# A change to a kernel

A Trainium2 kernel in raw Bass. Each change is traced through the code before it is run; then its result is given, and at the end why.

## The inputs

From the reference program:

~~~python
D_MODEL = 1024
BATCH = 1
SEQ = 256
DEPTH = 4
N_MIXERS = 3
GRID_W = 64
D_FF = 2816
NORM_EPS = 1e-6
HG_HEADS = 8
HG_DK = D_MODEL // HG_HEADS
HG_DV = D_MODEL // HG_HEADS
HG_CHUNK = 16
NA_HEADS = 16
NA_HEAD_DIM = D_MODEL // NA_HEADS
NA_WIN_R = 8
NA_WIN_C = 16
MLA_HEADS = 16
MLA_Q_LORA = 768
MLA_KV_LORA = 256
MLA_NOPE = 64
MLA_ROPE = 32
MLA_V = 64
ROPE_THETA = 10000.0
Q_BLOCK = 128
N_A = (DEPTH + 2) // 3
N_B = (DEPTH + 1) // 3
N_C = DEPTH // 3
NEG_INF = -1e30
DEPTH_2 = 2
HEAD_DIM = 64
CONV_CH = 256
CONV_K = 31
SC_CH = 256
SC_K = 3
SWA_Q_HEADS = 4
SWA_KV_HEADS = 2
WINDOW = 128
BLOCK = 128
FOX_HEADS = 4
N_BUCKETS = 32
MAX_DISTANCE = 128
N_BRANCH = 4
EPS = 1e-6
NEG_INF_2 = -1e30
SWA_COLS = (SWA_Q_HEADS + 2 * SWA_KV_HEADS) * HEAD_DIM
FOX_COLS = 3 * FOX_HEADS * HEAD_DIM + FOX_HEADS
SPLITS = tuple(int(s) for s in np.cumsum(_SIZES)[:-1])
IN_COLS = int(sum(_SIZES))
_drawn_inputs = setup_inputs
def setup_inputs(seed=0):
    out = dict(first_inputs(seed))
    for name, value in second_inputs(seed + 1).items():
        if name != "x":
            out[name + "_2"] = value
    return out
def setup_inputs(seed=0):
    import zlib
    import numpy as np
    out = dict(_drawn_inputs(seed))
    spreads = {}
    factors = {'na_q_norm': 8.0,
     'na_k_norm': 8.0,
     'mla_q_a_norm': 8.0,
     'mla_kv_a_norm': 8.0,
     'mla_q_norm': 8.0,
     'mla_k_norm': 8.0,
     'conf_dw_b_2': 4.549,
     'conf_ln_g_2': 45.752,
     'conf_ln_b_2': 113.125,
     'swa_q_norm_2': 50.442,
     'swa_k_norm_2': 56.626,
     'swa_sink_2': 200.0,
     'fox_q_norm_2': 54.164,
     'fox_k_norm_2': 58.955,
     'ffn2_norm_2': 12.257,
     'rel_bias_2': 49.096,
     'ffn1_norm_2': 8.0,
     'b_forget_2': 28.056,
     'mix_norm_2': 2.68}
    for name, (base, spread) in spreads.items():
        noise = np.random.default_rng([zlib.crc32(name.encode()), seed]).standard_normal(out[name].shape)
        drawn = base * np.exp(spread * noise) if base else spread * noise
        out[name] = __import__('jax').numpy.asarray(drawn.astype(out[name].dtype))
    for name, factor in factors.items():
        out[name] = (out[name] * factor).astype(out[name].dtype)
    return out
~~~

## The kernel

This version passes the check below. Parts that the changes do not touch are left out, as marked.

~~~python
from contextlib import ExitStack
import numpy as np
import concourse.bass as bass
from concourse import mybir
F32 = mybir.dt.float32
F32R = mybir.dt.float32r
BF16 = mybir.dt.bfloat16
U8 = mybir.dt.uint8
ACT = mybir.ActivationFunctionType
ALU = mybir.AluOpType
AX_X = mybir.AxisListType.X
P = 128
T = 256
TT = T // P
D = 1024
KC = D // P
# ... lines 17 to 23 left out
SPARE = 2
TILES = 16
SLAB = TILES * P
NEG = -1e30
HG_HEADS = 8
HG_LAYERS = (0, 3)
HALVES = (1, 2, 4, 8, 16, 32, 64)
GROUP = HG_HEADS // 2
# ... lines 32 to 37 left out
NA_DIM = 64
GRID_W = 64
# ... lines 40 to 43 left out
MLA_KV = 256
NOPE = 64
# ... lines 46 to 51 stand in the diff
MAX_DISTANCE = 128
LAYERS_1 = 4
# ... lines 54 to 58 left out
    at, out = 0, []
    for kind in MIXERS:
# ... lines 61 to 63 left out
        at = ffn2 + FFN_SLABS
        out.append((ffn1, mix, ffn2))
    return out, at
STAGES, SLABS = plan()
def gate_sigmoids():
    done, out = 0, []
    for kind in MIXERS:
# ... lines 71 to 77 left out
PARAMS = {}
def _params():
    at = 0
# ... lines 81 to 93 left out
CONSTS = {}
# ... lines 95 to 102 stand in the diff
    return at
# ... lines 104 to 110 stand in the diff
        return self[sem]
    def now(self, sem):
        return self.get(sem, 0)
def build(nc, W, PRM, CST, START, RPB, XIN, OUT, TOE_ROWS, TOE):
    ctx = ExitStack()
    with ctx:
        def sb(name, shape, dt=F32):
            return ctx.enter_context(nc.sbuf_tensor(name, shape, dt))
        def sem(name):
            return ctx.enter_context(nc.semaphore(name))
        raw = sb("raw", [P, RAW, SLAB])
        high = sb("high", [P, HIGH, SLAB], F32R)
        low = sb("low", [P, LOW, SLAB], F32R)
# ... lines 124 to 129 stand in the diff
        gs = sb("gs", [P, 2, T])
        sg = sb("sg", [P, 2, T])
        ends = sb("ends", [P, 2 * KC, T], F32R)
# ... lines 133 to 135 left out
        rstd = sb("rstd", [P, T])
        rstdT = sb("rstdT", [P, TT])
        var = sb("var", [P, 2, T])
        guess = sb("guess", [P, 2, T])
        newt = sb("newt", [P, 2 * T])
# ... lines 141 to 143 left out
        oml = sb("oml", [P, 2, HG_HEADS])
        noml = sb("noml", [P, 2, HG_HEADS])
        lbt = sb("lbt", [P, 6 * HG_HEADS])
# ... lines 147 to 152 stand in the diff
        gates, ups = wide[:, 0:2], wide[:, 2:4]
# ... lines 154 to 171 left out
        toe_loaded = sem("toe_loaded")
# ... lines 173 to 178 stand in the diff
        lb_max = sem("lb_max")
# ... lines 180 to 183 left out
        evac = sem("evac")
# ... lines 185 to 188 left out
        root_ready = sem("root_ready")
# ... lines 190 to 193 left out
        guess_ready = sem("guess_ready")
        rstd_ready = sem("rstd_ready")
        norm_ready = sem("norm_ready")
# ... lines 197 to 218 left out
        log_ready = sem("log_ready")
        rot_done = sem("rot_done")
        stored = sem("stored")
        def par(name, i=0, n=1, p=P):
            a, _ = PARAMS[name]
            return prm[0:p, a + i:a + i + n]
        def con(name, i=0, n=None, p=P):
            a, w = CONSTS[name]
            return cst[0:p, a + i:a + i + (w if n is None else n)]
        ident = con("ident")
        ones = con("ones")
        def region(at, n=1):
            return work[:, at * KC * T:(at + n) * KC * T]
# ... lines 232 to 259 left out
        hg_o, hg_sq = act3(0), act3(3)
# ... lines 261 to 265 left out
        squares_at = {"na": [bits(8, 2), bits(8, 3)], "branches": [bits(3, 0), bits(3, 1)]}
# ... lines 267 to 272 left out
        ml_krr, ml_sqr, ml_krot = act3(4)[:, 0, :], act3(4)[:, 1:5, :], act3(4)[:, 5, :]
        ml_rkv, ml_rq = act3(4)[:, 6, :], act3(4)[:, 7, :]
        ml_sqk, ml_qg = act3(0)[:, 0, :], act3(1)[:, 0:4, :]
        ml_v = region(6).rearrange("p (a n) -> p a n", a=TT)
        ml_sqn = act3(7)
        br_q, br_k = act3(0)[:, 0:4, :], act3(0)[:, 4:8, :]
        br_v = region(1)[:, 0:TT * 3 * P].rearrange("p (a n) -> p a n", a=TT)
        br_conv = region(1)[:, 768:1280].rearrange("p (a t) -> p a t", a=2)
        br_sq = region(1)[:, 1280:1792].rearrange("p (a t) -> p a t", a=2)
        UPAD, SPAD = CONV_K - 1, SC_K - 1
# ... lines 283 to 289 stand in the diff
        buffers["branches"] = [bits(9, j) for j in range(4)], [bits(3, 1), br_sq]
        br_sc = bits(3, 0)
# ... lines 292 to 298 stand in the diff
            half = SLAB // 2
# ... lines 300 to 307 left out
            def neighbourhood_bias(n):
# ... lines 309 to 312 left out
                sp.dma_start(na_b[rr * GRID_W:(rr + 1) * GRID_W, :, tt, key_row, :], src).then_inc(bias_loaded, 16)
            sp.dma_start(prm[:, :], PRM).then_inc(params_loaded, 16)
            sp.dma_start(x[:, :, :], XIN).then_inc(x_loaded, 16)
            sp.dma_start(raw[:, 0, 0:half], W[0][:, 0:half]).then_inc(first_half, 16)
            sp.dma_start(raw[:, 0, half:SLAB], W[0][:, half:SLAB]).then_inc(slab_loaded[0], 16)
            sp.dma_start(raw[:, 1, :], W[1]).then_inc(slab_loaded[1], 16)
            sp.dma_start(cst[:, :], CST).then_inc(consts_loaded, 16)
# ... lines 320 to 343 left out
        def _(pe):
# ... lines 345 to 431 left out
            def project_tokens(s, n_slabs, cols, k_per_slab):
                out = [bank() for _ in range(TT)]
                k = 0
                for j in range(n_slabs):
                    slab_in(s + j)
                    ks = list(range(k, min(k + k_per_slab, KC)))
                    for i, kk in enumerate(ks):
                        for tt in range(TT):
                            tok = slice(tt * P, (tt + 1) * P)
# ... lines 441 to 552 left out
            def hg(s):
# ... lines 554 to 579 left out
                def level(n, g):
                    half = HALVES[n]
# ... lines 582 to 612 left out
                def output_sums(g):
                    b = stat_bank()
                    for j in range(2):
# ... lines 616 to 622 stand in the diff
                def out_product(s, part, u):
                    if u == 0:
                        slab_in(s)
                    chunks(bank(), s, lambda k: mixed(GROUP * part + k), k_chunks=GROUP, first=8 * u).then_inc(slab_done if u else mid_done, 1)
# ... lines 627 to 637 left out
                def output_spread(q):
                    pe.wait_ge(root_ready, c.up(root_ready))
# ... lines 640 to 645 stand in the diff
                    project(s + 6 + n)
# ... lines 647 to 671 left out
                pe.wait_ge(mix_ready, c.up(mix_ready, GROUP))
# ... lines 673 to 688 left out
            def head_sums(kind, j, b):
# ... lines 690 to 704 stand in the diff
                for j in range(4):
                    spread(q, [(2 * j + i, acc[j][:, i, :]) for i in range(2)])
            def na(s):
# ... lines 708 to 727 left out
                pe.wait_ge(norm_ready, normed + 4)
# ... lines 729 to 734 left out
                pe.wait_ge(norm_ready, c.up(norm_ready, 8))
# ... lines 736 to 740 left out
                pe.wait_ge(ot_ready, ot_base + NA_HEADS // 2)
# ... lines 742 to 750 stand in the diff
                c.up(mix_ready, 9 + 2)
                c.up(norm_ready, 1 + 4 + 2 + 2)
                def up(s):
                    project(s, mixed, k_chunks=6)
                def keys_and_values(s):
                    slab_in(s)
                    for u in range(2):
                        chunks(bank(), s, lambda k: mixed(6 + k), k_chunks=2, first=8 * u).then_inc(mid_done, 1)
                        b = bank()
                        for tt in range(TT):
                            tok = slice(tt * P, (tt + 1) * P)
# ... lines 762 to 768 left out
                        last = nc.tensor.matmul(b[:, i, :], con("rot"), src, start=True, stop=True)
                    last.then_inc(rot_done, 1)
                def key_sums():
                    q, b = n_stat[0] % 2, stat_bank()
# ... lines 773 to 791 stand in the diff
                project(s + 2)
                pe.wait_ge(sq_ready, c.up(sq_ready))
                stats([(ones, ml_sq[:, 6 + i, :]) for i in range(2)])
# ... lines 795 to 798 left out
                pe.wait_ge(norm_ready, norms + 1)
# ... lines 800 to 813 left out
                pe.wait_ge(root_ready, c.up(root_ready))
# ... lines 815 to 818 left out
                for g in range(2):
                    pe.wait_ge(norm_ready, norms + 1 + g + 1)
# ... lines 821 to 828 left out
                ropes = bank()
# ... lines 830 to 955 left out
            def br_scores(h, tt):
                tok = slice(tt * P, (tt + 1) * P)
# ... lines 958 to 966 stand in the diff
                return br_v[:, kt, P + (h - SWA_HEADS) * 64:P + (h - SWA_HEADS) * 64 + 64]
            pe.wait_ge(zeros_ready, 1)
            ot_base = 0
            for layer, kind in enumerate(MIXERS):
                s1, sm, s2 = STAGES[layer]
# ... lines 972 to 976 left out
        def _(act):
# ... lines 978 to 984 left out
            def root(width, rows=P):
                tables("natural_log_exp_and_others")
                q = n_stat[0] % 2
                n_stat[0] += 1
                act.wait_ge(var_ready, c.up(var_ready))
                nc.scalar.activation(guess[0:rows, q, 0:width], var[0:rows, q, 0:width], ACT.Ln).then_inc(act_step, 1)
                act.wait_ge(act_step, c.up(act_step))
                nc.scalar.activation(guess[0:rows, q, 0:width], guess[0:rows, q, 0:width], ACT.Exp, scale=-0.5).then_inc(guess_ready, 1)
# ... lines 993 to 1080 left out
            def hg(s, which, gain):
# ... lines 1082 to 1094 left out
                def keys(n, g):
                    act.wait_ge(tree_ready, b_grown + GROWN[n - 1, g])
                    part = slice(g * GROUP, (g + 1) * GROUP)
# ... lines 1098 to 1147 left out
                for n in range(3, 7):
# ... lines 1149 to 1154 left out
                        output_highs(0)
# ... lines 1156 to 1168 stand in the diff
                c.up(tree_ready, len(GROWN))
# ... lines 1170 to 1176 left out
            def na(s, gain):
# ... lines 1178 to 1180 left out
                for j in range(8):
# ... lines 1182 to 1192 stand in the diff
                step = attention(NA_HEADS, "na", -1.0)
# ... lines 1194 to 1199 left out
            def mla(s, gain):
                def latents(*ks):
                    act.wait_ge(evac, c.up(evac))
                    square(ml_sq[:, ks[0]:ks[0] + 2, :], ml_c[:, ks[0]:ks[0] + 2, :])
                    for k in ks:
                        name, at = ("mla_kva", k - 6) if k >= 6 else ("mla_qa", k)
                        nc.scalar.activation(oh[:, k, :], ml_c[:, k, :], ACT.Identity, scale=par(name, at)).then_inc(ot_high, 1)
# ... lines 1207 to 1223 left out
                for j in range(2):
# ... lines 1225 to 1229 left out
                    if j == 0:
# ... lines 1231 to 1237 stand in the diff
                evacuated_square(ml_sqn[:, 2:4, :], ml_qn[:, 2:4, :])
# ... lines 1239 to 1245 stand in the diff
                evacuated_square(ml_sqn[:, 6:8, :], ml_qn[:, 6:8, :])
                ahead(s + 12)
# ... lines 1248 to 1254 stand in the diff
            def branches(s, gain, l):
# ... lines 1256 to 1259 left out
                for j in range(4):
                    src = (br_q[:, 0:2, :], br_k[:, 0:2, :], br_q[:, 2:4, :], br_k[:, 2:4, :])[j]
                    ahead(s + j)
# ... lines 1263 to 1274 stand in the diff
                sigmoid(sg[:, :, :], gs[:, :, :])
# ... lines 1276 to 1363 left out
            half = SLAB // 2
# ... lines 1365 to 1372 left out
            for layer, kind in enumerate(MIXERS):
                s1, sm, s2 = STAGES[layer]
# ... lines 1375 to 1387 left out
        def _(dve):
# ... lines 1389 to 1392 left out
            def link(ins):
                ins.then_inc(vec_step, 1)
                dve.wait_ge(vec_step, c.up(vec_step))
            def own(ins, signal):
                ins.then_inc(signal, 1)
                dve.wait_ge(signal, c.up(signal))
            def product(s=None):
                n = n_prod[0]
                n_prod[0] += 1
                if s is None:
                    dve.wait_ge(mid_done, c.up(mid_done))
                else:
                    dve.wait_ge(slab_done, s + 1)
                return prod[n % 2]
            def low_of(s, i=None):
                dve.wait_ge(high_ready, s + 1 if i is None else i * TURN + (s + 1))
                v.tensor_tensor(low[:, s % LOW, :], raw[:, s % RAW, :], high[:, s % HIGH, :].bitcast(F32),
                                ALU.subtract).then_inc(low_ready, 1)
# ... lines 1411 to 1415 left out
            def half_low(s, part, signal):
                if s >= LOW:
                    dve.wait_ge(slab_done, s + 1 - LOW)
                cols = slice(part * SLAB // 2, (part + 1) * SLAB // 2)
                v.tensor_tensor(low[:, s % LOW, cols], raw[:, s % RAW, cols], high[:, s % HIGH, cols].bitcast(F32),
                                ALU.subtract).then_inc(signal, 1)
            def variance(width, n, factor=1.0, rows=P):
                q = n_stat[0] % 2
                n_stat[0] += 1
                dve.wait_ge(stat_done, c.up(stat_done))
                v.tensor_scalar(var[0:rows, q, 0:width], stat[q][0:rows, :, :].rearrange("p a t -> p (a t)")[:, 0:width],
                                factor / n, factor * EPS, ALU.mult, ALU.add).then_inc(var_ready, 1)
                c.up(var_ready)
                return q
            def inverse_root(q, width, out=None, signal=None, rows=P):
                dve.wait_ge(guess_ready, c.up(guess_ready))
                y, w, t = guess[0:rows, q, 0:width], var[0:rows, q, 0:width], newt[0:rows, 0:width]
                out = y if out is None else out
                link(v.scalar_tensor_tensor(t, y, -0.5, y, ALU.mult, ALU.mult))
# ... lines 1435 to 1440 stand in the diff
                                       ALU.mult, ALU.subtract).then_inc(xg_ready, 1)
            def split(src, at, n, signal, out=None):
# ... lines 1443 to 1445 left out
            def low_part(chunk, gain):
                dve.wait_ge(xh_ready, c.up(xh_ready))
                v.scalar_tensor_tensor(xl[:, chunk, :], x[:, chunk, :], par(gain, chunk), xh[:, chunk, :].bitcast(F32),
                                       ALU.mult, ALU.subtract).then_inc(xg_ready, 1)
            def token_norm(s, low_early=False):
# ... lines 1451 to 1456 left out
                v.tensor_tensor(sqsum, x_squares[:, 0, :], x_squares[:, 1, :], ALU.add).then_inc(sum_ready, 1)
# ... lines 1458 to 1497 left out
            def ffn(s0, gain, low_early, between=None):
# ... lines 1499 to 1555 left out
                for j in range(4):
# ... lines 1557 to 1561 left out
                    ins = v.scalar_tensor_tensor(pair, acc[j][:, :, :], 0.5, pair, ALU.mult, ALU.add)
# ... lines 1563 to 1572 left out
            def attention(heads, kind, bias=None):
                probs, _ = buffers[kind]
                pairs = heads // 2
                def largest(h):
# ... lines 1577 to 1581 left out
                    for tt in range(TT):
                        added = bias(h, tt)
                        rows = b[:, tt, :].rearrange("p (r k) -> p r k", k=added.shape[-1])
# ... lines 1585 to 1610 left out
            def hg(s, which, gain):
# ... lines 1612 to 1633 left out
                def grow(n, g):
                    half = HALVES[n]
# ... lines 1636 to 1647 left out
                def taken(n, g):
                    half = HALVES[n]
                    nb = half_size // (2 * half)
                    pairs = pairs_of[g]
                    if half < HALVES[-1]:
# ... lines 1653 to 1659 left out
                        last.then_inc(vec_step, 1)
                        c.up(vec_step)
                        total[g] = new
                    if n == 0:
                        dve.wait_ge(copied, b_copied + COPIES["own", g])
# ... lines 1665 to 1676 left out
                def gated_outputs(g):
                    n = TREE_STEP["out", g]
                    dve.wait_ge(vec_step, c.now(vec_step))
                    for i in range(2):
                        b = 2 * g + i
                        dve.wait_ge(sq_ready, c.up(sq_ready))
                        last = v.scalar_tensor_tensor(hg_o[:, 2 * b:2 * b + 2, :], acc[2 * (n % 2) + i][:, :, :],
# ... lines 1684 to 1690 stand in the diff
                        dve.wait_ge(spread_done, c.up(spread_done))
# ... lines 1692 to 1694 left out
                def remainders(g):
                    for pair in (slice(2 * b, 2 * b + 2) for b in (2 * g, 2 * g + 1)):
                        dve.wait_ge(ot_high, c.up(ot_high))
                        v.tensor_tensor(ol[:, pair, :], hg_o[:, pair, :], oh[:, pair, :].bitcast(F32), ALU.subtract).then_inc(mix_ready, 2)
# ... lines 1699 to 1740 left out
                grow(3, 1)
# ... lines 1742 to 1748 stand in the diff
                output_root(q)
# ... lines 1750 to 1762 left out
                lows(s + 19)
# ... lines 1764 to 1770 stand in the diff
                remainders(1)
# ... lines 1772 to 1776 left out
            def na(s, gain):
                token_norm(s)
                def pair(out, m):
                    return out[:, 2 * m:2 * m + 2, :]
# ... lines 1781 to 1798 stand in the diff
                dve.wait_ge(bias_masked, NA_HEADS)
# ... lines 1800 to 1809 left out
            def mla(s, gain):
                def evacuated(out, bank, row):
                    own(v.tensor_tensor(out, bank[:, :, :], over(row, 2), ALU.mult), evac)
                def latent_lows(*ks):
                    for k in ks:
                        name, at = ("mla_kva", k - 6) if k >= 6 else ("mla_qa", k)
                        dve.wait_ge(ot_high, c.up(ot_high))
                        v.scalar_tensor_tensor(ol[:, k, :], ml_c[:, k, :], par(name, at), oh[:, k, :].bitcast(F32),
                                               ALU.mult, ALU.subtract).then_inc(mix_ready, 1)
# ... lines 1819 to 1828 left out
                    own(v.tensor_tensor(gs[:, 0:n, :], b[:, 0:n, :], over(con("sin"), n), ALU.mult), evac)
                    link(v.tensor_tensor(sg[:, 0:n, :], src, over(con("cos"), n), ALU.mult))
                    link(v.tensor_tensor(dst, gs[:, 0:n, :], sg[:, 0:n, :], ALU.add))
                def normed(out, gain, bank, signal=norm_ready):
                    dve.wait_ge(spread_done, c.up(spread_done))
                    if gain is None:
                        ins = v.tensor_tensor(out, out, bank[:, :, :], ALU.mult)
                    else:
                        ins = v.scalar_tensor_tensor(out, out, par(gain), bank[:, :, :], ALU.mult, ALU.mult)
# ... lines 1838 to 1841 left out
                def gained(m):
                    v.tensor_scalar(pair(ml_qg, m), pair(ml_qr, m), par("mla_qr"), None, ALU.mult).then_inc(mix_ready, 1)
# ... lines 1844 to 1864 left out
                for j in range(2):
# ... lines 1866 to 1869 left out
                    if j == 0:
                        rotation(ml_kr[:, 0:1, :], act3(4)[:, 5:6, :], 1)
                        inverse_root(latent_root, T, ml_rq)
                    lows(s + 5 + j)
# ... lines 1874 to 1882 stand in the diff
                for m in range(4):
                    normed(pair(ml_kn, m), "mla_kn", acc[m])
                evacuated(pair(ml_qn, 1), product(s + 9), ml_rq)
                lows(s + 9)
                for g in range(2):
# ... lines 1888 to 1897 stand in the diff
                dve.wait_ge(sq_ready, c.up(sq_ready, 3))
# ... lines 1899 to 1903 left out
                    normed(pair(ml_qn, m), "mla_qn", acc[2 + m])
# ... lines 1905 to 1915 stand in the diff
                    n_prod[0] += 1
                    normed(*((pair(ml_qr, 1), None, b) if j == 0 else (pair(ml_qn, 1 + j), "mla_qn", b)), signal=evac)
# ... lines 1918 to 1920 left out
            def branches(s, l, gain):
                token_norm(s)
                pads = (br_u[:, :, 0:UPAD], br_t[:, :, 0:SPAD])
                for pad in pads:
                    v.memset(pad, 0.0).then_inc(vec_step, 1)
                    c.up(vec_step)
                pairs = [(br_q[:, 0:2, :], f"swq{l}"), (br_k[:, 0:2, :], f"swk{l}"), (br_q[:, 2:4, :], f"fxq{l}"), (br_k[:, 2:4, :], f"fxk{l}")]
                for j in range(5):
# ... lines 1929 to 1952 stand in the diff
                        st, mx, b = small[:, h % 4, :], small[:, 4 + h % 4, 0:2], acc[2 * (i % 2) + h % 2][:, :, :]
# ... lines 1954 to 1958 left out
                                last = v.tensor_tensor_reduce(b[:, tt, :], b[:, tt, :], con("fxmask", tt * T, T), -1.0, -NEG, ALU.add, ALU.min, st[:, tt:tt + 1])
                        if h < SWA_HEADS:
                            link(last)
                            v.tensor_scalar(st[:, 0:2], mx, par(f"sink{l}", h), -1.0, ALU.max, ALU.mult).then_inc(logits_ready, 1)
# ... lines 1963 to 2125 left out
            dve.wait_ge(high_ready, 1)
            half_low(0, 1, low_ready)
# ... lines 2128 to 2134 stand in the diff
                link(v.tensor_tensor(rest, rest, lbt[:, 3 * n:4 * n], ALU.add))
                link(v.tensor_tensor(whole, rest, lbt[:, 0:n], ALU.add))
                link(v.reciprocal(whole, whole))
# ... lines 2138 to 2141 left out
            for layer, kind in enumerate(MIXERS):
                s1, sm, s2 = STAGES[layer]
# ... lines 2144 to 2157 left out
        def _(pool):
# ... lines 2159 to 2165 left out
            for tt in range(TT):
                for h in range(SWA_HEADS):
                    nc.gpsimd.tensor_tensor(toe[:, tt, h, :], toe[:, tt, h, :], start_const[:, SWMASK + tt * T:SWMASK + (tt + 1) * T],
                                            ALU.add).then_inc(toe_masked, 1)
# ... lines 2170 to 2176 left out
                nc.gpsimd.tensor_tensor(b, b, over(con("namask"), 4 * TT), ALU.add).then_inc(bias_masked, 1)
            steps = 0
            gates(SIG_HG[1])
            for l in range(LAYERS_2):
# ... lines 2181 to 2185 left out
                for k in range(1, CONV_K):
# ... lines 2187 to 2189 left out
                    ins = nc.gpsimd.tensor_tensor(out, out, br_tap, ALU.add)
# ... lines 2191 to 2196 left out
def tiles(w, k_chunks, width=P):
# ... lines 2198 to 2200 left out
    at = 0
# ... lines 2202 to 2204 left out
def features(stream, s, w, k_chunks=KC, per_slab=2):
    t = tiles(w, k_chunks)
    for j in range(0, t.shape[0], per_slab):
        fill(stream, s + j // per_slab, [t[n, k] for n in range(j, j + per_slab) for k in range(k_chunks)])
def token_major(stream, s, w, k_per_slab):
    rows = w.reshape(-1, P, w.shape[1])
# ... lines 2211 to 2218 left out
    for i, (kind, f) in enumerate(order):
# ... lines 2220 to 2224 left out
def constants():
    c = np.zeros((P, N_CONSTS), np.float32)
    start = np.zeros((P, N_START), np.float32)
    def put(name, a):
        at, w = CONSTS[name]
# ... lines 2230 to 2241 stand in the diff
        if o % ROPE < half:
            rot[o + half, o] = -1.0
# ... lines 2244 to 2248 left out
    put("cos", np.tile(np.cos(ang.astype(np.float32)), (P // half, 1)))
    put("sin", np.tile(np.sin(ang.astype(np.float32)), (P // half, 1)))
    cols = np.arange(GRID_W)
    first = np.clip(cols - NA_WIN_C // 2, 0, GRID_W - NA_WIN_C)
    inside = (cols[None] >= first[:, None]) & (cols[None] < first[:, None] + NA_WIN_C)
    put("namask", np.tile(np.where(inside, 0.0, NEG), (2, 1))[:, ::-1])
# ... lines 2255 to 2267 left out
    bucket = np.where(d < exact, d, np.minimum(large, BUCKETS - 1))
    hot = np.zeros((BUCKETS, 2 * T))
# ... lines 2270 to 2276 stand in the diff
    return c, start
def layout(z):
    stream = np.zeros((SLABS + SPARE, P, SLAB), np.float32)
    prm = np.zeros((P, N_PARAMS), np.float32)
    def put(name, a):
        at, w = PARAMS[name]
# ... lines 2283 to 2288 stand in the diff
        l2 = layer - LAYERS_1
        if l2 < 0:
# ... lines 2291 to 2300 left out
        kind = MIXERS[layer]
# ... lines 2302 to 2322 left out
        elif kind == "mla":
            w = z["mla_w_in"][0]
            features(stream, sm, np.concatenate([w[:, MLA_Q:D], w[:, :MLA_Q]], axis=1))
            features(stream, sm + 4, np.tile(w[:, D:], (1, P // ROPE)), per_slab=1)
# ... lines 2327 to 2340 left out
        else:
            w = z["w_in_2"][l2]
            cuts = np.cumsum([256, 256, 256, 256, 256, 256, 128, 128, 256, 256, 256, 4])
            c_a, c_b, s_b, s_c, s_x, a_q, a_k, a_v, f_q, f_k, f_v, f_f, gates = np.split(w, cuts, axis=1)
            kk = a_k.reshape(D, 2, 1, 64)
            features(stream, sm, a_q)
# ... lines 2347 to 2353 stand in the diff
            g = np.split(gates, 4, axis=1)
            for at, b in ((12, 1), (17, 2), (21, 3), (27, 0)):
                features(stream, sm + at, g[b])
# ... lines 2357 to 2359 left out
            put(f"dw{l2}", z["conf_dw_2"][l2].reshape(CONV_K, 2, P).transpose(2, 1, 0).reshape(P, -1))
            put(f"sc{l2}", z["sc_conv_2"][l2].reshape(SC_K, 2, P).transpose(2, 1, 0).reshape(P, -1))
            for n, name in (("dwb", "conf_dw_b_2"), ("lng", "conf_ln_g_2"), ("lnb", "conf_ln_b_2")):
# ... lines 2363 to 2369 stand in the diff
    put("na_k", twice(z["na_k_norm"][0]))
    put("mla_qa", by_chunk(z["mla_q_a_norm"][0]))
    put("mla_kva", by_chunk(z["mla_kv_a_norm"][0]))
    for n in "qk":
        g = z[f"mla_{n}_norm"][0]
        put(f"mla_{n}n", twice(g[:NOPE]))
        put(f"mla_{n}r", np.tile(g[NOPE:], 4)[:, None])
    put("relb", z["rel_bias_2"])
    return stream, prm
def kernel(**inputs):
# ... lines 2380 to 2382 left out
    stream, prm = layout(z)
# ... lines 2384 to 2401 left out
~~~

## The check

Each version is built for the chip and then run in the instruction-level simulator with its race detector on. The run must end, and the outputs must be finite and agree with the reference within bounds. A version can fail by a data race, a semaphore race, a deadlock, NaN or inf, wrong values, a read of memory that it has not written, or a refusal by the build. The simulator fills memory that was never written with NaN and refuses most reads of bytes that still belong to an earlier tile. The race detector takes semaphore waits and drains, with what follows from them, as order. Queue order serves between TensorE's matmuls and transposes, except in the row-tile case below; on another engine it does not order a compute instruction's write after an earlier compute instruction's read, whatever the distance. It also counts as data races, when nothing orders them, two engines on one PSUM bank and 32-partition quadrant, reads included; two matmuls from different row tiles of one tiling mode into one bank and quadrant; and two Pool instructions in which different Q7 cores both read or both write the same 16 partitions, the cores being counted from each operand's start partition. A wait on an engine's compute instruction covers its earlier compute instructions. Most reads of SBUF or PSUM bytes last written under another tensor's name are refused, padding included.

## Change 1, to the kernel above

~~~diff
--- before.py
+++ after.py
@@ -46,6 +46,7 @@
 ROPE = 32
 SWA_HEADS = 4
 FOX_HEADS = 4
+FOX_ROWS = 32 + FOX_HEADS
 CONV_K = 31
 SC_K = 3
 BUCKETS = 32
@@ -95,8 +96,8 @@
 def _consts():
     at = 0
     for name, width in (
-        [("ident", P), ("ones", P), ("heads", 38), ("whole", 38), ("ropes", 36), ("spread", 4 * P), ("rot", P)]
-        + [("cos", T), ("sin", T), ("namask", GRID_W), ("fxmask", TT * T), ("select", FOX_HEADS)]
+        [("ident", P), ("ones", P), ("heads", 70), ("whole", 70), ("ropes", 68), ("rot", P)]
+        + [("cos", T), ("sin", T), ("namask", GRID_W), ("fxmask", TT * T), ("pad", 160)]
     ):
         CONSTS[name] = (at, width)
         at += width
@@ -104,7 +105,9 @@
 N_CONSTS = _consts()
 HOT, SWMASK = 0, 2 * T
 LEVELS = SWMASK + TT * T
-N_START = LEVELS + len(HALVES) * P
+PICKS = LEVELS + len(HALVES) * P
+N_PICKS = 4 * P + FOX_HEADS
+N_START = PICKS + N_PICKS
 class Counts(dict):
     def up(self, sem, n=1):
         self[sem] = self.get(sem, 0) + n
@@ -124,6 +127,7 @@
         levels = sb("levels", [P, len(HALVES), P], U8)
         prm = sb("prm", [P, N_PARAMS])
         cst = sb("cst", [P, N_CONSTS])
+        picks = sb("picks", [P, N_PICKS], F32R)
         x = sb("x", [P, KC, T])
         xs = sb("xs", [P, 2, KC, T], F32R)
         xh, xl = xs[:, 0], xs[:, 1]
@@ -147,6 +151,7 @@
         zero16 = sb("zero16", [1, 4 * P], BF16)
         small = sb("small", [P, 8, 8])
         work = sb("work", [P, 10 * KC * T])
+        roots = sb("roots", [P, 2, T], F32R)
         acc = [ctx.enter_context(nc.psum_tensor(f"acc{i}", [P, 2, T], F32)) for i in range(4)]
         wide = ctx.enter_context(nc.psum_tensor("wide", [P, 4, 2, T], F32))
         prod, stat = [wide[:, 0], wide[:, 2]], [wide[:, 1], wide[:, 3]]
@@ -173,6 +178,7 @@
         toe_rows_done = sem("toe_rows_done")
         toe_masked = sem("toe_masked")
         toe_kept = sem("toe_kept")
+        picks_ready = sem("picks_ready")
         zeros_ready = sem("zeros_ready")
         vec_step = sem("vec_step")
         act_step = sem("act_step")
@@ -283,7 +289,8 @@
         br_u = region(2)[:, 0:2 * (T + UPAD)].rearrange("p (a t) -> p a t", a=2)
         br_t = region(2)[:, 572:572 + 2 * (T + SPAD)].rearrange("p (a t) -> p a t", a=2)
         br_sb = region(2)[:, 1088:1600].rearrange("p (a t) -> p a t", a=2)
-        br_x, br_l, br_cum, br_ncum = (region(3)[0:FOX_HEADS, 1024 + i * T:1024 + (i + 1) * T] for i in range(4))
+        br_x, br_l, br_cum, br_ncum = (region(3)[0:FOX_ROWS, 1024 + i * T:1024 + (i + 1) * T] for i in range(4))
+        br_cumr, br_ncumr = roots[0:FOX_ROWS, 0, :], roots[0:FOX_ROWS, 1, :]
         br_g = region(4, 3).rearrange("p (c t) -> p c t", t=T)
         br_m = act3(7)
         br_tap = region(1)[:, 1792:2048]
@@ -292,7 +299,7 @@
         toe = region(8).rearrange("p (a h t) -> p a h t", a=TT, h=SWA_HEADS)
         toe_rows = region(3)[0:SWA_HEADS, 0:2 * T]
         x_squares = act3(2)
-        start_const = region(1)[:, 0:N_START]
+        start_const = region(0, 2)[:, 0:N_START]
         block = ctx.enter_context(nc.Block())
         @block.sync
         def _(sp):
@@ -616,7 +623,7 @@
                         pe.wait_ge(sq_ready, c.up(sq_ready))
                         for i in range(2):
                             at = 2 * j + i
-                            last = nc.tensor.matmul(b[0:32, 0, :], con("whole", 6 - 2 * at, 32), hg_sq[:, GROUP * g + at, :],
+                            last = nc.tensor.matmul(b[0:64, 0, :], con("whole", 6 - 2 * at, 64), hg_sq[:, GROUP * g + at, :],
                                                     start=(at == 0), stop=(at == 3))
                     last.then_inc(stat_done, 1)
                     return (n_stat[0] - 1) % 2
@@ -640,6 +647,7 @@
                     for j in range(2):
                         b = bank()
                         spread(q, [(2 * j + i, b[:, i, :]) for i in range(2)])
+                pe.wait_ge(picks_ready, 1)
                 own_tokens(0)
                 level(0, 0)
                 for n in range(1, 6):
@@ -690,15 +698,14 @@
                 pe.wait_ge(sq_ready, c.up(sq_ready))
                 for i in range(2):
                     g, at = (2 * j + i) // 4, (2 * j + i) % 4
-                    last = nc.tensor.matmul(b[32 * g:32 * g + 32, 0, :], con("heads", 6 - 2 * at, 32), squares_at[kind][j % 2][:, i, :],
+                    last = nc.tensor.matmul(b[64 * g:64 * g + 64, 0, :], con("heads", 6 - 2 * at, 64), squares_at[kind][j % 2][:, i, :],
                                             start=(at == 0), stop=(at == 3))
                 last.then_inc(stat_done if j == 3 else sq_taken, 1)
             def spread(q, chunks_out):
                 for chunk, out in chunks_out:
                     g, at = chunk // 4, chunk % 4
-                    a, _ = CONSTS["spread"]
-                    rows = slice(32 * g, 32 * g + 8)
-                    last = nc.tensor.matmul(out, cst[rows, a + at * P:a + (at + 1) * P], guess[rows, q, 0:T], start=True, stop=True)
+                    rows = slice(64 * g, 64 * g + 64)
+                    last = nc.tensor.matmul(out, picks[rows, at * P:(at + 1) * P], roots[rows, q, :], start=True, stop=True)
                 last.then_inc(spread_done, 1)
             def spread_heads(q):
                 pe.wait_ge(root_ready, c.up(root_ready))
@@ -742,9 +749,8 @@
                 out_projection(s + 12)
             def spread_ropes(q, g, chunks_out):
                 for at, out in chunks_out:
-                    a, _ = CONSTS["spread"]
-                    rows = slice(32 * g, 32 * g + 8)
-                    last = nc.tensor.matmul(out, cst[rows, a + 2 * P * at:a + 2 * P * (at + 1):2], guess[rows, q, 0:T], start=True, stop=True)
+                    rows = slice(64 * g, 64 * g + 64)
+                    last = nc.tensor.matmul(out, picks[rows, 2 * P * at:2 * P * (at + 1):2], roots[rows, q, :], start=True, stop=True)
                 last.then_inc(spread_done, 1)
             def mla(s):
                 mixes, norms = c.now(mix_ready), c.now(norm_ready)
@@ -773,19 +779,19 @@
                     pe.wait_ge(sq_ready, c.up(sq_ready, 5))
                     for g in range(2):
                         for at in range(4):
-                            nc.tensor.matmul(b[32 * g:32 * g + 32, 0, :], con("heads", 6 - 2 * at, 32), ml_sqn[:, 4 * g + at, :],
+                            nc.tensor.matmul(b[64 * g:64 * g + 64, 0, :], con("heads", 6 - 2 * at, 64), ml_sqn[:, 4 * g + at, :],
                                              start=(at == 0), stop=False)
-                        last = nc.tensor.matmul(b[32 * g:32 * g + 32, 0, :], ones[0:ROPE, 0:32], ml_sqk[0:ROPE, :], start=False, stop=True)
+                        last = nc.tensor.matmul(b[64 * g:64 * g + 64, 0, :], ones[0:ROPE, 0:64], ml_sqk[0:ROPE, :], start=False, stop=True)
                     last.then_inc(stat_done, 1)
                     return q
                 def query_sums(half, b, part):
                     pe.wait_ge(sq_ready, c.up(sq_ready))
                     for i in range(2):
                         if part == 0:
-                            nc.tensor.matmul(b[0:32, 0, :], con("ropes", 4 - 4 * i, 32), ml_sqr[:, 2 * half + i, :], start=(i == 0), stop=False)
+                            nc.tensor.matmul(b[0:64, 0, :], con("ropes", 4 - 4 * i, 64), ml_sqr[:, 2 * half + i, :], start=(i == 0), stop=False)
                         else:
                             at = 2 * part - 2 + i
-                            last = nc.tensor.matmul(b[0:32, 0, :], con("heads", 6 - 2 * at, 32), ml_sqn[:, 4 * half + at, :], start=False, stop=(at == 3))
+                            last = nc.tensor.matmul(b[0:64, 0, :], con("heads", 6 - 2 * at, 64), ml_sqn[:, 4 * half + at, :], start=False, stop=(at == 3))
                     if part == 2:
                         last.then_inc(stat_done, 1)
                 opening(s, False)
@@ -958,9 +964,10 @@
                 if h < SWA_HEADS:
                     return [(br_q[half64(h), h // 2, tok], br_k[half64(h), h // 2, :])]
                 g = h - SWA_HEADS
+                pick = picks[0:FOX_ROWS, 4 * P + g:4 * P + g + 1]
                 return [(br_q[half64(g), 2 + g // 2, tok], br_k[half64(g), 2 + g // 2, :]),
-                        (br_cum[0:FOX_HEADS, tok], con("select", g, 1, FOX_HEADS).to_broadcast([FOX_HEADS, T])),
-                        (con("select", g, 1, FOX_HEADS).to_broadcast([FOX_HEADS, P]), br_ncum[0:FOX_HEADS, :])]
+                        (br_cumr[:, tok], pick.to_broadcast([FOX_ROWS, T])),
+                        (pick.to_broadcast([FOX_ROWS, P]), br_ncumr)]
             def br_values(h, kt):
                 if h < SWA_HEADS:
                     return br_v[:, kt, (h // 2) * 64:(h // 2) * 64 + 64]
@@ -1156,13 +1163,13 @@
                     if n == 3:
                         output_squares(0)
                     if n == 4:
-                        root(T, 32)
+                        root(T, 64)
                 c.up(gate_ready)
                 tables("natural_log_exp_and_others")
                 copy(("across", 1), hg_ao)
                 ahead(s + 20)
                 output_squares(1)
-                root(T, 32)
+                root(T, 64)
                 c.up(evac, 4)
                 output_highs(1)
                 ahead(s + 21)
@@ -1182,11 +1189,11 @@
                     ahead(s + j)
                     head_square("na", j, (na_q if j < 4 else na_k)[:, 2 * (j % 4):2 * (j % 4) + 2, :], taken.get(j))
                     if j == 4:
-                        root(T, 64)
+                        root(T, P)
                 c.up(sq_taken, 6)
                 c.up(var_ready)
                 ahead(s + 8)
-                root(T, 64)
+                root(T, P)
                 n_stat[0] += 1
                 c.up(evac, 4)
                 ahead(s + 9, 2)
@@ -1231,7 +1238,7 @@
                         c.up(evac)
                 ahead(s + 7)
                 evacuated_square(ml_sqr[:, 0:2, :], ml_qr[:, 0:2, :])
-                root(T, 64)
+                root(T, P)
                 ahead(s + 8)
                 evacuated_square(ml_sqn[:, 0:2, :], ml_qn[:, 0:2, :])
                 c.up(evac)
@@ -1239,7 +1246,7 @@
                 ahead(s + 9)
                 ahead(s + 10)
                 evacuated_square(ml_sqr[:, 2:4, :], ml_qr[:, 2:4, :])
-                root(T, 32)
+                root(T, 64)
                 ahead(s + 11)
                 evacuated_square(ml_sqn[:, 4:6, :], ml_qn[:, 4:6, :])
                 c.up(evac, 2)
@@ -1248,7 +1255,7 @@
                 c.up(evac, 3)
                 step = attention(MLA_HEADS, "mla")
                 step(0)
-                root(T, 32)
+                root(T, 64)
                 for i in range(1, MLA_HEADS // 2 + 3):
                     step(i)
                 complete(gain, evac, s + 13)
@@ -1263,12 +1270,12 @@
                     head_square("branches", j, src, base + j - 1 if j >= 2 else None)
                 c.up(sq_taken, 3)
                 ahead(s + 4)
-                root(T, 64)
+                root(T, P)
                 ahead(s + 5, 2)
                 act.wait_ge(aux_ready, c.up(aux_ready))
                 nc.scalar.activation(br_l, br_cum, ACT.Exp, scale=-1.0).then_inc(act_step, 1)
                 act.wait_ge(act_step, c.up(act_step))
-                nc.scalar.activation(br_l, br_l, ACT.Ln, bias=con("ones", 0, 1, FOX_HEADS)).then_inc(log_ready, 1)
+                nc.scalar.activation(br_l, br_l, ACT.Ln, bias=con("ones", 0, 1, FOX_ROWS)).then_inc(log_ready, 1)
                 c.up(evac, 1)
                 skip_stat()
                 c.up(evac, 2)
@@ -1435,6 +1442,18 @@
                 link(v.tensor_tensor(t, t, w, ALU.mult))
                 own(v.scalar_tensor_tensor(out, t, 1.5, y, ALU.add, ALU.mult), signal or vec_step)
                 return out
+            def head_roots(q, rows):
+                dve.wait_ge(guess_ready, c.up(guess_ready))
+                y, w, t = guess[0:rows, q, 0:T], var[0:rows, q, 0:T], newt[0:rows, 0:T]
+                link(v.scalar_tensor_tensor(t, y, -0.5, y, ALU.mult, ALU.mult))
+                link(v.tensor_tensor(t, t, w, ALU.mult))
+                v.scalar_tensor_tensor(roots[0:rows, q, :], t, 1.5, y, ALU.add, ALU.mult).then_inc(vec_step, 1)
+                v.scalar_tensor_tensor(y, t, 1.5, y, ALU.add, ALU.mult).then_inc(vec_step, 1)
+                dve.wait_ge(vec_step, c.up(vec_step, 2))
+                for g in range(rows // 64):
+                    part = slice(64 * g + 32, 64 * g + 64)
+                    last = v.tensor_tensor(roots[part, q, :], guess[part, q, 0:T], roots[part, q, :].bitcast(F32), ALU.subtract)
+                own(last, root_ready)
             def next_norm(chunk, gain):
                 link(v.tensor_scalar(xh[:, chunk, :], x[:, chunk, :], par(gain, chunk), None, ALU.mult))
                 v.scalar_tensor_tensor(xl[:, chunk, :], x[:, chunk, :], par(gain, chunk), xh[:, chunk, :].bitcast(F32),
@@ -1684,7 +1703,7 @@
                                                       par(f"hg_g{HG_LAYERS[which]}"), hg_sg[b], ALU.mult, ALU.mult)
                     own(last, mix_taken)
                 def output_root(q):
-                    inverse_root(q, T, signal=root_ready, rows=32)
+                    head_roots(q, 64)
                 def normed_outputs(g):
                     pairs = [slice(2 * b, 2 * b + 2) for b in (2 * g, 2 * g + 1)]
                     for pair in pairs:
@@ -1742,7 +1761,7 @@
                 lows(s + 16)
                 taken(3, 1)
                 gate(17)
-                q = variance(T, P, rows=32)
+                q = variance(T, P, rows=64)
                 grow(4, 1)
                 dve.wait_ge(gate_ready, c.now(gate_ready) + 1)
                 gated_outputs(0)
@@ -1764,7 +1783,7 @@
                 dve.wait_ge(gate_ready, c.up(gate_ready))
                 gated_outputs(1)
                 part_sum(2)
-                q = variance(T, P, rows=32)
+                q = variance(T, P, rows=64)
                 output_root(q)
                 part_sum(3)
                 normed_outputs(1)
@@ -1781,18 +1800,18 @@
                 for j in range(8):
                     scaled(pair(na_q if j < 4 else na_k, j % 4), product(s + j)[:, :, :])
                     if j == 4:
-                        q = variance(T, NA_DIM, rows=64)
+                        q = variance(T, NA_DIM, rows=P)
                     if j == 5:
-                        inverse_root(q, T, signal=root_ready, rows=64)
+                        head_roots(q, P)
                     if j == 7:
                         head_norms([(pair(na_q, m), "na_q") for m in range(4)])
                     lows(s + j)
                 c.up(sq_ready, 8)
                 columns(q)
                 lows(s + 8)
-                k = variance(T, NA_DIM, rows=64)
+                k = variance(T, NA_DIM, rows=P)
                 n_stat[0] += 1
-                inverse_root(k, T, signal=root_ready, rows=64)
+                head_roots(k, P)
                 values(s + 9, na_v, 2 * T, 0)
                 lows(s + 9)
                 head_norms([(pair(na_k, m), "na_k") for m in range(4)])
@@ -1874,9 +1893,9 @@
                 evacuated(pair(ml_qr, 0), product(s + 7), ml_rq)
                 gained(0)
                 lows(s + 7)
-                k = variance(T, NOPE + ROPE, rows=64)
+                k = variance(T, NOPE + ROPE, rows=P)
                 evacuated(pair(ml_qn, 0), product(s + 8), ml_rq)
-                inverse_root(k, T, signal=root_ready, rows=64)
+                head_roots(k, P)
                 lows(s + 8)
                 dve.wait_ge(sq_ready, c.up(sq_ready, 1 + 3 + 1 + 4 + 1))
                 rotation(pair(ml_qg, 0), pair(ml_qr, 0), 2)
@@ -1888,10 +1907,10 @@
                     dve.wait_ge(spread_done, c.up(spread_done))
                     v.tensor_tensor(pair(ml_kr, g), over(ml_krot, 2), acc[g][:, :, :], ALU.mult).then_inc(norm_ready, 1)
                     c.up(norm_ready)
-                q = variance(T, NOPE + ROPE, float(NOPE + ROPE), rows=32)
+                q = variance(T, NOPE + ROPE, float(NOPE + ROPE), rows=64)
                 evacuated(pair(ml_qr, 1), product(s + 10), ml_rq)
                 gained(1)
-                inverse_root(q, T, signal=root_ready, rows=32)
+                head_roots(q, 64)
                 lows(s + 10)
                 evacuated(pair(ml_qn, 2), product(s + 11), ml_rq)
                 lows(s + 11)
@@ -1905,11 +1924,11 @@
                 evacuated(pair(ml_qn, 3), product(s + 12), ml_rq)
                 step = attention(MLA_HEADS, "mla")
                 step(0)
-                q = variance(T, NOPE + ROPE, float(NOPE + ROPE), rows=32)
+                q = variance(T, NOPE + ROPE, float(NOPE + ROPE), rows=64)
                 lows(s + 12)
                 c.up(sq_ready, 2)
                 step(1)
-                inverse_root(q, T, signal=root_ready, rows=32)
+                head_roots(q, 64)
                 step(2)
                 for j in range(3):
                     b = prod[n_prod[0] % 2]
@@ -1929,24 +1948,24 @@
                     if j < 4:
                         scaled(pairs[j][0], product(s + j)[:, :, :])
                     else:
-                        own(v.tensor_tensor(br_x, product(s + 4)[0:FOX_HEADS, 0, :], rstd[0:FOX_HEADS, :], ALU.mult), evac)
+                        own(v.tensor_tensor(br_x, product(s + 4)[0:FOX_ROWS, 0, :], rstd[0:FOX_ROWS, :], ALU.mult), evac)
                     lows(s + j)
                 c.up(sq_ready, 4)
-                q = variance(T, 64, rows=64)
+                q = variance(T, 64, rows=P)
                 columns()
-                inverse_root(q, T, signal=root_ready, rows=64)
+                head_roots(q, P)
                 values(s + 6, br_v, 3 * P)
                 lows(s + 5, 2)
                 head_norms(pairs)
-                link(v.tensor_scalar(br_x, br_x, par(f"bf{l}", 0, 1, FOX_HEADS), None, ALU.add))
+                link(v.tensor_scalar(br_x, br_x, par(f"bf{l}", 0, 1, FOX_ROWS), None, ALU.add))
                 link(v.tensor_scalar(br_ncum, br_x, -1.0, None, ALU.mult))
                 own(v.tensor_tensor(br_cum, br_x, br_ncum, ALU.max), aux_ready)
                 dve.wait_ge(log_ready, c.up(log_ready))
                 link(v.scalar_tensor_tensor(br_x, br_x, 0.0, br_l, ALU.min, ALU.subtract))
-                link(v.tensor_tensor_scan(br_l, con("ones", 0, 1, FOX_HEADS).to_broadcast([FOX_HEADS, T]), br_x, 0.0, ALU.mult, ALU.add))
-                v.tensor_scalar(br_cum, br_l, 1.0, None, ALU.mult).then_inc(vec_step, 1)
-                c.up(vec_step)
-                own(v.tensor_scalar(br_ncum, br_l, -1.0, None, ALU.mult), norm_ready)
+                link(v.tensor_tensor_scan(br_l, con("ones", 0, 1, FOX_ROWS).to_broadcast([FOX_ROWS, T]), br_x, 0.0, ALU.mult, ALU.add))
+                link(v.tensor_copy(br_cumr, br_l))
+                link(v.tensor_tensor(br_cumr[32:FOX_ROWS, :], br_l[32:FOX_ROWS, :], br_cumr[32:FOX_ROWS, :].bitcast(F32), ALU.subtract))
+                own(v.tensor_scalar(br_ncumr, br_cumr.bitcast(F32), -1.0, None, ALU.mult), norm_ready)
                 probs, _ = buffers["branches"]
                 def largest(i):
                     for h in (2 * i, 2 * i + 1):
@@ -2128,7 +2147,8 @@
             def tables_of_start():
                 dve.wait_ge(consts_loaded, 16)
                 dve.wait_ge(start_loaded, 16)
-                link(v.tensor_copy(levels.rearrange("p n t -> p (n t)"), start_const[:, LEVELS:N_START]))
+                link(v.tensor_copy(levels.rearrange("p n t -> p (n t)"), start_const[:, LEVELS:PICKS]))
+                own(v.tensor_copy(picks[:, :], start_const[:, PICKS:N_START]), picks_ready)
                 dve.wait_ge(lb_exp, 1)
                 rest, whole = lbt[:, 4 * n:5 * n], lbt[:, 5 * n:6 * n]
                 link(v.tensor_tensor(rest, lbt[:, n:2 * n], lbt[:, 2 * n:3 * n], ALU.add))
@@ -2230,12 +2250,15 @@
         c[:a.shape[0], at:at + a.shape[1]] = a
     i = np.arange(P)
     t = np.arange(T)
+    def twice_wide(n):
+        cols = np.arange(n)[None]
+        return np.where(cols >= 32 + n - 64, cols - 32, cols)
     put("ident", np.eye(P))
     put("ones", np.ones((P, P)))
-    put("heads", (i[:, None] // 64 + 6 == np.arange(38)[None]) * 1.0)
-    put("whole", (np.arange(38)[None] // 2 == 3) * np.ones((P, 1)))
-    put("spread", (i[:, None] % 32 == np.arange(4 * P)[None] // 64) * 1.0)
-    put("ropes", (i[:, None] // ROPE + 4 == np.arange(36)[None]) * 1.0)
+    put("heads", (i[:, None] // 64 + 6 == twice_wide(70)) * 1.0)
+    put("whole", (twice_wide(70) // 2 == 3) * np.ones((P, 1)))
+    start[:, PICKS:PICKS + 4 * P] = i[:, None] % 32 == np.arange(4 * P)[None] // 64
+    put("ropes", (i[:, None] // ROPE + 4 == twice_wide(68)) * 1.0)
     half = ROPE // 2
     rot = np.zeros((P, P))
     for o in range(P):
@@ -2270,7 +2293,7 @@
     for dd in range(P):
         hot[bucket[dd], T - 1 + dd] = 1.0
     start[:BUCKETS, HOT:HOT + 2 * T] = hot
-    put("select", np.eye(FOX_HEADS))
+    start[:32 + FOX_HEADS, PICKS + 4 * P:N_START] = i[:32 + FOX_HEADS, None] % 32 == np.arange(FOX_HEADS)[None]
     for n, h in enumerate(HALVES):
         start[:, LEVELS + n * P:LEVELS + (n + 1) * P] = ((i[:, None] // (2 * h) == i[None] // (2 * h))
                                                          & (i[:, None] // h % 2 != i[None] // h % 2))
@@ -2283,6 +2306,11 @@
         prm[:a.shape[0], at:at + a.shape[1]] = a
     def by_chunk(a):
         return a.reshape(-1, P).T
+    def rows_twice(a):
+        wide = np.zeros((a.shape[0], P), np.float32)
+        for at in (0, 32):
+            wide[:, at:at + FOX_HEADS] = a
+        return wide
     def twice(a):
         return np.concatenate([a, a])[:, None]
     for layer, (s1, sm, s2) in enumerate(STAGES):
@@ -2347,7 +2375,7 @@
             features(stream, sm + 1, np.concatenate([kk, kk], axis=2).reshape(D, 256))
             features(stream, sm + 2, f_q)
             features(stream, sm + 3, f_k)
-            features(stream, sm + 4, np.concatenate([f_f, np.zeros((D, P - FOX_HEADS), np.float32)], axis=1), per_slab=1)
+            features(stream, sm + 4, rows_twice(f_f), per_slab=1)
             token_major(stream, sm + 5, np.concatenate([a_v, f_v], axis=1), 5)
             for n, a in enumerate((c_b, c_a, s_c, s_x, s_b)):
                 features(stream, sm + 7 + n, a)
@@ -2363,7 +2391,7 @@
                 put(f"{n}{l2}", by_chunk(z[name][l2]))
             for n, name in (("swq", "swa_q_norm_2"), ("swk", "swa_k_norm_2"), ("fxq", "fox_q_norm_2"), ("fxk", "fox_k_norm_2")):
                 put(f"{n}{l2}", twice(z[name][l2]))
-            put(f"bf{l2}", z["b_forget_2"][l2][:, None])
+            put(f"bf{l2}", rows_twice(z["b_forget_2"][l2][None]).T)
             put(f"sink{l2}", np.tile(z["swa_sink_2"][l2][None], (P, 1)))
     put("hg_lb", by_chunk(z["hg_lb_logits"]))
     put("na_q", twice(z["na_q_norm"][0]))
~~~

### Trace

1. The hunks in order.
- Constants: `FOX_ROWS` = 36; `heads`, `whole` and `ropes` become 70, 70 and 68 wide; `spread` and `select` leave `cst`; `pad` of 160 enters. `PICKS` and `N_PICKS` extend `start_const`.
- Buffers: F32R `picks` and F32R `roots` are new, as is semaphore `picks_ready`. `br_x`, `br_l`, `br_cum` and `br_ncum` become 36 rows; `br_cumr` and `br_ncumr` lie in `roots`. `start_const` moves from `region(1)` to `region(0, 2)`.
- PE: head sums write 64 rows per group; spreads read 64 rows of `picks` and `roots`; PE waits `picks_ready`; fox scores use K = 36.
- ACT: `root` heights double; the `Ln` bias has 36 rows.
- DVE: `head_roots` replaces `inverse_root(..., signal=root_ready)`; variance heights double; the forget-gate chain writes a high and a low part; start tables fill `picks`.
- Host: doubled columns, picks, forget weights and bias.

2. Sizes. `LEVELS` = 512 + 512 = 1024; `PICKS` = 1024 + 896 = 1920; `N_PICKS` = 516; `N_START` = 2436. `region(0, 2)` holds 4096 floats, so the slice fits. SBUF gains 2064 + 2048 bytes per partition, and `cst` loses (628 - 368) * 4 = 1040 bytes. Net growth is 3072 bytes; the whole total cannot be formed from printed lines.

3. Does the doubled selector place heads correctly? For `heads`, n = 70, so columns from 38 on take the value col - 32. At `at` = 0 the window is 6..69: output row 0 sees 6, and row 32 sees column 38, value 6. Both sum head 0. At `at` = 3 the window is 0..63: rows 6 and 38 see value 6, while rows 32 to 37 see 32..37 and match nothing. A middle value, `at` = 1, window 4..67: rows 2 and 34 see 6. `ropes`, n = 68, has its threshold at 36: for i = 1 rows 4 and 36 match value 4. Sums are right and unselected rows are zero, so variance there is EPS-scaled and positive. No NaN arises.

4. Do spreads add high and low? Picks row p is one where p % 32 equals column // 64. Rows 0..7 carry high parts and rows 32..39 low parts of `roots`; the sum of both is the root. All 64 rows of each group are written by `head_roots`, whose first write covers `rows` = 64 or 128. `g` = 1 is used where rows is P. The operands share the start partition 64g. Arithmetic closes.

5. Who writes `picks`? `own(v.tensor_copy(picks[:, :], start_const[:, PICKS:N_START]), picks_ready)` follows the wait on `start_loaded`. In PE, `pe.wait_ge(picks_ready, 1)` stands in hg before the first level. MIXERS begins with hg by `HG_LAYERS = (0, 3)`, so it precedes every spread.

6. The move of `start_const`: is region 0 free until Pool has read SWMASK at columns 512..1023? Pool reads `start_const[:, SWMASK + tt * T:...]`, while hg uses `act3(0)` for `hg_o`. The waits around the first writers are in left-out lines. This remains open and does not carry the verdict.

7. `head_roots`, run for q = 0 and rows = 64. `y` is `guess[0:64, 0, 0:256]`, `t` is `newt`.
- Instruction a: `t` from `y`, linked.
- Instruction b: `t` from `t`, `w`, linked.
- Instruction c: `v.scalar_tensor_tensor(roots[0:rows, q, :], t, 1.5, y, ...)`, reads `t` and `y`, increments `vec_step`.
- Instruction d: `v.scalar_tensor_tensor(y, t, 1.5, y, ...)`, reads `t` and `y`, writes `y`, increments `vec_step`.
- Then `dve.wait_ge(vec_step, c.up(vec_step, 2))`.
Question: is d's write of `y` ordered after c's read of `y`? The only wait stands after both, and neither is a `link`. With `vec_step` at v before c, the wait is for v + 2 and begins after d is issued. The check states that on an engine other than TensorE queue order does not order a write after an earlier read. The read and the write cover the same 64 partitions and 256 columns of `guess`. Nothing orders them. The old `inverse_root` had one instruction here, whose own input and output coincide, so the pair is new. The Trainium skill's VectorE page also warns that the DRAIN gap is not a data-visibility fence. This is a data race on each call by that rule, first in hg of layer 0.

8. The rest of `head_roots`. The subtraction reads `guess` and `roots` after the wait for both and writes `roots[32:64]` in place. For rows = 128 two disjoint slices are used, and `own` on the last covers both. That part is ordered.

9. Fox scores. For g = 1, the first pair presumably reads partitions 64..127 through `half64`, K = 64, a 64-row tile at row 64. The next pairs read `br_cumr` and `pick` at partitions 0..35, K = 36, which needs a 64-row tile at row 0. All accumulate into `acc[2 * (i % 2) + h % 2][:, tt, :]`, one bank. Before the change K = 4 used a 32-row tile, another tiling mode. Now they are different row tiles of one mode in one bank and quadrants, which the PSUM page of the Trainium skill says software must keep apart. The loop that issues them is left out, so a wait between them cannot be excluded, but none is visible. For g = 0 both start at row 0, with no conflict.

10. Forget gate. `br_x` takes 36 product rows; features columns 0..3 and 32..35 carry the four weights, others zero. The scan gives both copies. `link(v.tensor_copy(br_cumr, br_l))` rounds, then rows 32..35 become the remainder, linked, then `br_ncumr` reads them. Rows 4..31 are finite and pick rows there are zero for g in 0..3. Ordered and right.

11. Weighing. The selectors, `picks` order and gate chain hold. Step 7 is met first, on every schedule, in the first hg layer; step 9 would be a second fault of the same class. A build refusal has no printed support. The forecast is a data race on `guess` between the two unlinked VectorE instructions in `head_roots`.

Verdict before the run: it fails with a data race (chance of passing: 7 in 100).

### Result

The version failed with a data race.

~~~text
PsumBankConflict: PSUM bank conflict (core 0): PE WRITE(acc1) and the earlier PE WRITE(acc1) both use PSUM bank 1, partitions 0-31, and nothing orders them: the earlier instruction is PE instruction #16290 and engine PE is only synchronized with PE instructions through #16188. PSUM collision: two Tensor Engine matmuls from different row tiles (stationary operands at SBUF partitions 64 and 0, tiling mode 64x128) write the same PSUM bank quadrant (partitions 0-127 and 0-127) without ordering. The PE array runs different row tiles of one tiling mode concurrently; on trn2 this is NRT error 1004 (PSUM_COLLISION) at 4 or more fp32 columns per matmul and silently wrong sums at 1-2 columns.
Prior Instruction I-11683 :  PE Matmult out=[dt.float32@acc1_set:[[512, 128], [1, 256]]] in=[dt.float32@work_set+1312256:[[20480, 64], [1, 256]], dt.float32@work_set+1311232:[[20480, 64], [1, 128]]] start_tensor_calc=True stop_tensor_calc=False tile_size=(64, 128) tile_position=(64, 0) 
Current Instruction I-11685 :  PE Matmult out=[dt.float32@acc1_set:[[512, 128], [1, 256]]] in=[dt.float32r@picks_set+513:[[516, 36], [0, 256]], dt.float32r@roots_set:[[512, 36], [1, 128]]] start_tensor_calc=False stop_tensor_calc=False tile_size=(64, 128) tile_position=(0, 0) 
~~~

## Trying a fix

Step 9 found it: odd fox heads contract K = 64 at SBUF partition 64 (I-11683), then K = 36 at 0 (I-11685), both tiling mode 64x128, in acc1. Repair: give the gate pairs K above 64. Step 7's `guess` pair is printed too and gets a link by the check's printed rule.

~~~diff
--- before.py
+++ after.py
@@ -47,5 +47,5 @@
 SWA_HEADS = 4
 FOX_HEADS = 4
-FOX_ROWS = 32 + FOX_HEADS
+FOX_ROWS = 64 + FOX_HEADS
 CONV_K = 31
 SC_K = 3
@@ -1448,7 +1448,6 @@
                 link(v.scalar_tensor_tensor(t, y, -0.5, y, ALU.mult, ALU.mult))
                 link(v.tensor_tensor(t, t, w, ALU.mult))
-                v.scalar_tensor_tensor(roots[0:rows, q, :], t, 1.5, y, ALU.add, ALU.mult).then_inc(vec_step, 1)
-                v.scalar_tensor_tensor(y, t, 1.5, y, ALU.add, ALU.mult).then_inc(vec_step, 1)
-                dve.wait_ge(vec_step, c.up(vec_step, 2))
+                link(v.scalar_tensor_tensor(roots[0:rows, q, :], t, 1.5, y, ALU.add, ALU.mult))
+                link(v.scalar_tensor_tensor(y, t, 1.5, y, ALU.add, ALU.mult))
                 for g in range(rows // 64):
                     part = slice(64 * g + 32, 64 * g + 64)
@@ -1965,5 +1964,5 @@
                 link(v.tensor_tensor_scan(br_l, con("ones", 0, 1, FOX_ROWS).to_broadcast([FOX_ROWS, T]), br_x, 0.0, ALU.mult, ALU.add))
                 link(v.tensor_copy(br_cumr, br_l))
-                link(v.tensor_tensor(br_cumr[32:FOX_ROWS, :], br_l[32:FOX_ROWS, :], br_cumr[32:FOX_ROWS, :].bitcast(F32), ALU.subtract))
+                link(v.tensor_tensor(br_cumr[64:FOX_ROWS, :], br_l[64:FOX_ROWS, :], br_cumr[64:FOX_ROWS, :].bitcast(F32), ALU.subtract))
                 own(v.tensor_scalar(br_ncumr, br_cumr.bitcast(F32), -1.0, None, ALU.mult), norm_ready)
                 probs, _ = buffers["branches"]
@@ -2294,5 +2293,5 @@
         hot[bucket[dd], T - 1 + dd] = 1.0
     start[:BUCKETS, HOT:HOT + 2 * T] = hot
-    start[:32 + FOX_HEADS, PICKS + 4 * P:N_START] = i[:32 + FOX_HEADS, None] % 32 == np.arange(FOX_HEADS)[None]
+    start[:FOX_ROWS, PICKS + 4 * P:N_START] = i[:FOX_ROWS, None] % 64 == np.arange(FOX_HEADS)[None]
     for n, h in enumerate(HALVES):
         start[:, LEVELS + n * P:LEVELS + (n + 1) * P] = ((i[:, None] // (2 * h) == i[None] // (2 * h))
@@ -2309,5 +2308,5 @@
     def rows_twice(a):
         wide = np.zeros((a.shape[0], P), np.float32)
-        for at in (0, 32):
+        for at in (0, 64):
             wide[:, at:at + FOX_HEADS] = a
         return wide
~~~

With `FOX_ROWS` = 68 the gate pairs take the full row tile, a different mode from the 64-row tiles. High parts sit in rows 0 to 3, low parts in 64 to 67; weights, bias and picks follow, and rows between meet zero picks. The two links add the same two counts to `vec_step`. No buffer grows. The remaining risks are a hidden reader of the added rows in `region(3)` and values outside the bounds, both judged small. Chance of passing: 82 in 100.

The patched version passed the check.

The run confirms that the patched version passes the check; it was not run on a chip. The wider contraction cures the PSUM fault, which does not need the two links. The link for step 7's `guess` pair rests on the check's printed rule, and no run confirms that it is needed: the failing run reported only the PE pair. The gate pairs give up 64-row tiles for a full-height one.

## Why change 1 failed

The deciding rule is in the check, the message and the Trainium skill's PSUM page: different row tiles of one tiling mode may not write one bank and quadrant unordered. TensorE queue order does not serve there. Before the change the gate terms had `FOX_HEADS` = 4 rows, by inference a tile of a smaller mode, and the check counts only row tiles of one mode.

A chip would be harmed: the page gives error 1004 at 4 or more fp32 columns per matmul, and each score matmul writes 256.

The trace in hindsight. The verdict, a data race, was right, but step 11 ranked the wrong cause first and forecast the race on `guess`. Step 9 had the reported one, with the correct tiles and bank.

Step 7 is not confirmed: "This is a data race on each call". It follows the check's printed rule on a write after an earlier read, but `head_roots` runs in hg long before the fox scores, and the failing run reported only the PE pair. The printed lines do not show why no race on `guess` was reported, and the patched version links the two instructions, so its pass does not bear on this. The simulator settles nothing about silicon there.

Step 11 is false where it says "Step 7 is met first" and forecasts the race on `guess`: the run reported the pair of step 9.

Step 3 is false for `key_sums`: "unselected rows are zero". `ones[0:ROPE, 0:64]` adds to all 64 rows; the variance stays positive.

Step 9 left a hidden wait open; the message excludes it. Step 6 rested on left-out lines; the pass with that move kept closes it for the checker.

To carry over. When a change enlarges K in a matmul that accumulates beside others, recompute each operand's row-tile size and start row; two row tiles of the same mode must not write one PSUM bank and quadrant unordered.
